# A change to a kernel

A Trainium2 kernel in Tile. Each change is traced through the code before it is run; then its result is given, and at the end why.

## The inputs

From the reference program:

~~~python
D_MODEL = 1024
BATCH = 1
SEQ = 512
DEPTH = 2
CHUNK = 128
N_MIXERS = 2
N_SGU_LAYERS = (DEPTH + 1) // 2
N_RET_LAYERS = DEPTH // 2
EPS = 1e-6
SGU_WIDTH = D_MODEL
SGU_GROUPS = 8
SGU_GROUP_DIM = SGU_WIDTH // SGU_GROUPS
RET_HEADS = 4
RET_QK_DIM = D_MODEL // RET_HEADS
RET_V_DIM = 2 * D_MODEL // RET_HEADS
RET_QK_WIDTH = RET_HEADS * RET_QK_DIM
RET_V_WIDTH = RET_HEADS * RET_V_DIM
RET_IN_WIDTH = 2 * RET_QK_WIDTH + 2 * RET_V_WIDTH
ROPE_BASE = 10000.0
FFN_HIDDEN = -(-8 * D_MODEL // (3 * 256)) * 256
kernel_name = "hybrid_sgu_retention_trunk"
_drawn_inputs = setup_inputs
def setup_inputs(seed: int = 0) -> dict:
    key = jax.random.key(seed)
    ks = jax.random.split(key, 16)
    f32 = jnp.float32
    def nrm(k, shape, scale):
        return jax.random.normal(k, shape, f32) * scale
    na, nb = N_SGU_LAYERS, N_RET_LAYERS
    x = jax.random.normal(ks[0], (BATCH, SEQ, D_MODEL), f32)
    positions = jnp.broadcast_to(jnp.arange(SEQ, dtype=jnp.int32), (BATCH, SEQ))
    return {
        "x": x,
        "positions": positions,
        "mix_norm_g": 1.0 + nrm(ks[1], (DEPTH, D_MODEL), 0.02),
        "ffn_norm_g": 1.0 + nrm(ks[2], (DEPTH, D_MODEL), 0.02),
        "final_norm_g": 1.0 + nrm(ks[3], (D_MODEL,), 0.02),
        "sgu_w_in": nrm(ks[4], (na, D_MODEL, 2 * SGU_WIDTH), D_MODEL ** -0.5),
        "sgu_w_s": nrm(ks[5], (na, SGU_GROUPS, CHUNK, CHUNK), CHUNK ** -0.5),
        "sgu_b_s": 1.0 + nrm(ks[6], (na, SGU_GROUPS, CHUNK), 0.02),
        "sgu_ln_g": 1.0 + nrm(ks[7], (na, SGU_WIDTH), 0.02),
        "sgu_ln_b": nrm(ks[8], (na, SGU_WIDTH), 0.02),
        "sgu_w_out": nrm(ks[9], (na, SGU_WIDTH, D_MODEL), SGU_WIDTH ** -0.5),
        "ret_w_in": nrm(ks[10], (nb, D_MODEL, RET_IN_WIDTH), D_MODEL ** -0.5),
        "ret_gn_g": 1.0 + nrm(ks[11], (nb, RET_V_WIDTH), 0.02),
        "ret_w_out": nrm(ks[12], (nb, RET_V_WIDTH, D_MODEL), RET_V_WIDTH ** -0.5),
        "ffn_w_gu": nrm(ks[13], (DEPTH, D_MODEL, 2 * FFN_HIDDEN), D_MODEL ** -0.5),
        "ffn_w_down": nrm(ks[14], (DEPTH, FFN_HIDDEN, D_MODEL), FFN_HIDDEN ** -0.5),
    }
def setup_inputs(seed=0):
    import zlib
    import numpy as np
    out = dict(_drawn_inputs(seed))
    spreads = {}
    factors = {'ffn_norm_g': 2.939,
     'final_norm_g': 3.003,
     'sgu_b_s': 3.881,
     'sgu_ln_g': 5.808,
     'sgu_ln_b': 6.458,
     'ret_gn_g': 7.015}
    for name, (base, spread) in spreads.items():
        noise = np.random.default_rng([zlib.crc32(name.encode()), seed]).standard_normal(out[name].shape)
        drawn = base * np.exp(spread * noise) if base else spread * noise
        out[name] = __import__('jax').numpy.asarray(drawn.astype(out[name].dtype))
    for name, factor in factors.items():
        out[name] = (out[name] * factor).astype(out[name].dtype)
    return out
~~~

## The kernel

This version passes the check below. Parts that the changes do not touch are left out, as marked.

~~~python
from contextlib import ExitStack
import concourse.bass as bass
import concourse.tile as tile
from concourse import mybir
from concourse.masks import make_identity
from concourse._compat import with_exitstack
F32 = mybir.dt.float32
F32R = mybir.dt.float32r
I32 = mybir.dt.int32
AF = mybir.ActivationFunctionType
ALU = mybir.AluOpType
PSUM = bass.MemoryType.PSUM
P = 128
T = 512
D = 1024
NC = T // P
KD = D // P
FF = 2816
KF = FF // P
HEADS = 4
GROUPS = 8
WAKE = 5
PREP = 5
FETCH = 8
ADD = 8
STEP = 3
LOAD = 3
HIGH = 6
SUM = 7
N_GEN = 38
N_TMP = 5
L6 = 0
L4 = 0
EPS = 1e-6
INV2PI = 0.15915494309189535
TWOPI = 6.283185307179586
def inv2pi_parts():
    parts, rest, bit = [], INV2PI_EXACT, 14
    for _ in range(5):
        whole = rest >> (EXACT_BITS - bit)
        parts.append(float(whole) * 2.0 ** -bit)
        rest -= whole << (EXACT_BITS - bit)
        bit += 12
    return parts
EXACT_BITS = 96
INV2PI_EXACT = 0x28BE60DB9391054A7F09D5F4
class Job:
    def __init__(self, run, steps=(), work=True):
        self.run, self.steps, self.work = run, list(steps), work
class Chain:
    going = []
    def __init__(self, *steps):
        self.steps = list(steps)
        self.step()
        Chain.going.append(self)
    def step(self):
        if self.steps:
            self.steps.pop(0)()
    def finish(self):
        while self.steps:
            self.step()
    @staticmethod
    def all_step():
        going, Chain.going = Chain.going, []
        for c in going:
            c.step()
        Chain.going = [c for c in going + Chain.going if c.steps]
def pipeline(jobs):
    weighted = [j for j in jobs if j.steps]
    leads = sorted({n for j in weighted for n, _ in j.steps})
    at = dict.fromkeys(leads, 0)
    done = 0
    for job in jobs:
        for n in leads if done else leads[::-1]:
            while at[n] < min(len(weighted), done + n):
                for m, step in weighted[at[n]].steps:
                    if m == n:
                        step()
                at[n] += 1
        if job.steps:
            done += 1
        if job.work:
            Chain.all_step()
        job.run()
@with_exitstack
def trunk(ctx, tc, x, positions, mix_g, ffn_g, fin_g, sgu_w_in, sgu_w_s, sgu_b_s, sgu_ln_g, sgu_ln_b,
          sgu_w_out, ret_w_in, ret_gn_g, ret_w_out, ffn_w_gu, ffn_w_down, invf, decay, out):
    nc = tc.nc
    const = ctx.enter_context(tc.tile_pool(name="const", bufs=1))
    xpool = ctx.enter_context(tc.tile_pool(name="xpool", bufs=1))
    gen = ctx.enter_context(tc.tile_pool(name="gen", bufs=N_GEN))
    xp = ctx.enter_context(tc.tile_pool(name="xp", bufs=2))
    tmp = ctx.enter_context(tc.tile_pool(name="tmp", bufs=N_TMP))
    small = ctx.enter_context(tc.tile_pool(name="small", bufs=2))
    psp = ctx.enter_context(tc.tile_pool(name="psp", bufs=1, space=PSUM))
    W2 = 2 * T
    H = T // 2
    def G(name, dtype=F32, shape=(P, 2, T)):
        return gen.tile(list(shape), dtype, tag="g", name=name)
    def XT(name, shape=(P, KD, T)):
        return xp.tile(list(shape), F32R, tag="x", name=name)
    def TMP(name):
        return tmp.tile([P, T], F32, tag="t", name=name)
    ps_free = [0, 1, 2, 3]
    ps_held = []
    def PS(name, shape=(P, 2, T)):
        s = ps_free.pop(0)
        t = psp.tile(list(shape), F32, tag=f"ps{s}", name=name)
        ps_held.append((t, s))
        return t
    def done(*tiles):
        for t in tiles:
            i = next(i for i, (u, _) in enumerate(ps_held) if u is t)
            ps_free.append(ps_held.pop(i)[1])
    def f32(t):
        return t.bitcast(F32)
    jobs = []
    def then(fn, work=False):
        jobs.append(Job(fn, work=work))
    late = []
    def late_one():
        if late:
            late.pop(0)()
    ident = const.tile([P, P], F32, name="ident")
    make_identity(nc, ident)
    ones = const.tile([P, P], F32, name="ones")
    nc.gpsimd.memset(ones, 1.0)
    eps = const.tile([P, 1], F32, name="eps")
    nc.gpsimd.memset(eps, EPS)
    onesr = const.tile([P, P], F32R, name="onesr")
    nc.vector.tensor_copy(onesr, ones)
    nc.scalar.activation(const.tile([P, 1], F32, name="first"), ones[:, 0:1], AF.Gelu_apprx_tanh)
    wake = PS("wake")
    for _ in range(WAKE):
        nc.tensor.matmul(wake[:, 0, 0:P], ones, ones, start=True, stop=True)
    done(wake)
    rows_in = {}
    def load_rows(queue, name, *srcs):
        n = sum(w.shape[0] * w.shape[1] for w in srcs) // P
        rows_in[name] = const.tile([n, P], F32, name=f"{name}_rows")
        r = 0
        for w in srcs:
            k = w.shape[0] * w.shape[1] // P
            queue.dma_start(rows_in[name][r:r + k], w.rearrange("l (m p) -> (l m) p", p=P))
            r += k
    def rows_to_cols(name):
        n = rows_in[name].shape[0]
        ps = PS(f"{name}_ps")
        nc.tensor.transpose(ps[:, 0, 0:n], rows_in[name], ident[0:n, 0:n])
        cols = const.tile([P, n], F32, name=f"{name}_cols")
        nc.vector.tensor_copy(cols, ps[:, 0, 0:n])
        done(ps)
        return lambda m: cols[:, m:m + 1]
    def fetch_tile(name, w, k0, nk, slices):
        wr = G(f"wr_{name}")
        c = 0
        for c0, n in slices:
            src = w[k0 * P:(k0 + nk) * P, c0:c0 + n].rearrange("(a p) n -> p a n", p=P)
            nc.sync.dma_start(wr[:, 0:nk, c:c + n], src)
            c += n
        return wr
    def halves(src, name, nk=2, cols=None):
        wh, wl = G(f"wh_{name}", F32R), G(f"wl_{name}", F32R)
        h, l, s = wh[:, 0:nk, :], wl[:, 0:nk, :], src[:, 0:nk, :]
        def high():
            if cols is None:
                nc.scalar.activation(h, s, AF.Copy)
            else:
                for a in range(nk):
                    nc.scalar.activation(h[:, a, :], s[:, a, :], AF.Copy, scale=cols[a])
        def low():
            if cols is None:
                nc.vector.tensor_tensor(l, s, f32(h), ALU.subtract)
            else:
                for a in range(nk):
                    nc.vector.scalar_tensor_tensor(l[:, a, :], s[:, a, :], cols[a], f32(h[:, a, :]), ALU.mult, ALU.subtract)
        return (wh, wl), high, low
    class Weights:
        def __init__(self, name, w, k0, slices, col_of=None):
            self.name, self.w, self.k0, self.slices = name, w, k0, slices
            self.cols = None if col_of is None else [col_of(k0 + a) for a in range(2)]
        def fetch(self):
            self.raw = fetch_tile(self.name, self.w, self.k0, 2, self.slices)
        def high(self):
            (self.h, self.l), high, self.low = halves(self.raw, self.name, 2, self.cols)
            high()
        def job(self, run):
            return Job(run, [(FETCH, self.fetch), (HIGH, self.high), (PREP, lambda: self.low())])
    def three(o, ah, al, bh, bl, start, stop):
        nc.tensor.matmul(o, ah, bh, start=start, stop=False, skip_group_check=True)
        nc.tensor.matmul(o, ah, bl, start=False, stop=False, skip_group_check=True)
        nc.tensor.matmul(o, al, bh, start=False, stop=stop, skip_group_check=True)
    xn = {}
    X = xpool.tile([P, NC, D], F32, name="X")
    def project_t(name, w, slices, evac, col_of=None, halves=False, mid=None):
        ws = [Weights(f"{name}_{kp}", w, 2 * kp, slices, col_of) for kp in range(KD // 2)]
        ps = []
        def run(kp, t0, t1):
            if not ps:
                ps.extend(PS(f"ps_{name}_{i}") for i in range(2))
            for m in range(4):
                o = ps[m // 2][:, m % 2, t0:t1]
                for a in range(2):
                    k = 2 * kp + a
                    sl = slice(m * P, (m + 1) * P)
                    first = k == 0 and (t1 == T)
                    three(o, ws[kp].h[:, a, sl], ws[kp].l[:, a, sl], xn["h"][:, k, t0:t1], xn["l"][:, k, t0:t1],
                          first, k == KD - 1)
        for kp in range(KD // 2):
            if halves:
                jobs.append(ws[kp].job(lambda kp=kp: run(kp, H, T)))
                if kp in (0, 2):
                    then(late_one)
            else:
                jobs.append(ws[kp].job(lambda kp=kp: run(kp, 0, T)))
            if mid and kp in mid:
                then(mid[kp])
        rest = []
        if halves:
            for kp in range(KD // 2):
                rest.append(Job(lambda kp=kp: run(kp, 0, H)))
                if mid and ("h", kp) in mid:
                    rest.append(Job(mid["h", kp], work=False))
        rest.append(Job(lambda: (evac(ps), done(*ps)), work=False))
        if not halves:
            jobs.extend(rest)
        return rest
    def project_n(name, w, slices, evac, col_of=None):
        ws = [Weights(f"{name}_{kp}", w, 2 * kp, slices, col_of) for kp in range(KD // 2)]
        ps = []
        def run(kp):
            if not ps:
                ps.extend(PS(f"ps_{name}_{i}") for i in range(2))
            for c in range(NC):
                natural_step(ps[c // 2][:, c % 2, :], c, kp, (ws[kp].h, ws[kp].l))
        for kp in range(KD // 2):
            jobs.append(ws[kp].job(lambda kp=kp: run(kp)))
        then(lambda: (evac(ps), done(*ps)))
    def natural_step(o, c, kp, w):
        wh, wl = w
        for a in range(2):
            k = 2 * kp + a
            sl = slice(c * P, (c + 1) * P)
            three(o, xn["h"][:, k, sl], xn["l"][:, k, sl], wh[:, a, :], wl[:, a, :], k == 0, k == KD - 1)
    ORDER = ("P1", "P7", "P6", "Q4", "P5", "P2", "P3")
    LATER = ("P1", "P7", "P6", "P2", "P5", "Q4", "P3")
    BLOCKS = {"P1": ("11",), "P7": ("22", "12"), "P6": ("22", "12", "11"), "Q4": ("22", "12", "11", "21"),
              "P5": ("12", "11"), "P2": ("21",), "P3": ("22",)}
    FROM = {"P6": "P7", "Q4": "P6"}
    def seven(name, w, groups, c1, c2, A, evac, mid=None, look=3, turned=False, order=ORDER, dma=(), onto=(),
              between=()):
        later = {"P6": L6, "Q4": L4} if "P6" in onto else {}
        steps = [(g, s, min(2, len(up) - s)) for g, (up, low) in enumerate(groups) for s in range(0, len(up), 2)]
        chain = {"P1": "X", "P7": "Y", "P6": "X", "Q4": "Y", "P5": "X", "P2": "Z", "P3": "X"}
        asks = [(p, g) for p in order for g in range(len(groups))]
        raw = {}
        parts = {}
        acc = {}
        def source(b, g, s, nk):
            k0 = groups[g][int(b[0]) - 1][s]
            c0 = (c1, c2)[int(b[1]) - 1]
            return w[k0 * P:(k0 + nk) * P, c0:c0 + T].rearrange("(a p) n -> p a n", p=P)
        def load(p, b, g, s, nk):
            raw[p, b, g, s] = G(f"wr_{name}_{p}{b}_{g}_{s}")
            nc.sync.dma_start(raw[p, b, g, s][:, 0:nk, :], source(b, g, s, nk))
        def add(p, b, g, s, nk):
            nc.gpsimd.dma_start(raw[p, 0, g, s][:, 0:nk, :], source(b, g, s, nk), accum_op=ALU.add)
        def fetch(p, g, s, nk):
            bs = BLOCKS[p]
            def first():
                load(p, bs[0], g, s, nk)
                raw[p, 0, g, s] = raw[p, bs[0], g, s]
            def second(b):
                return lambda: load(p, b, g, s, nk)
            if p in dma:
                n = len(bs) - 1
                return [(ADD + STEP * (n - 1) + LOAD, first)] + [
                    (ADD + STEP * (n - 1 - i), lambda b=b: add(p, b, g, s, nk)) for i, b in enumerate(bs[1:])]
            if p in FROM:
                return [(FETCH, second("21"))] if p == "Q4" and p not in onto else []
            if p == "P5":
                return [(FETCH, first)]
            return [(FETCH, first)] + [(FETCH, second(b)) for b in bs[1:]]
        def prepare(p, g, s, nk):
            lows = {}
            def plus(a, b):
                a, b = raw[a][:, 0:nk, :], raw[b][:, 0:nk, :]
                nc.vector.tensor_tensor(a, a, b, ALU.add)
            def total():
                if p in FROM:
                    raw[p, 0, g, s] = raw[FROM[p], 0, g, s]
                if p == "P7":
                    plus((p, 0, g, s), (p, "12", g, s))
                elif p == "P5":
                    plus((p, 0, g, s), ("P1", "11", g, s))
                elif p == "P6" and p not in onto:
                    plus((p, 0, g, s), ("P1", "11", g, s))
                elif p == "Q4" and p not in onto:
                    plus((p, 0, g, s), (p, "21", g, s))
            def high():
                parts[p, g, s], high_, lows[0] = halves(raw[p, 0, g, s], f"{name}_{p}_{g}_{s}", nk)
                high_()
            def low():
                lows[0]()
                for q in onto:
                    if FROM[q] == p:
                        add(p, BLOCKS[q][-1], g, s, nk)
            return ([] if p in dma else [(SUM, total)]) + [(HIGH, high), (PREP, low)]
        opens = ("P1", "P7", "P2")
        closes = ("Q4", "P2", "P3")
        chain = {"P1": "X", "P7": "Y", "P6": "X", "Q4": "Y", "P5": "X", "P2": "Z", "P3": "X"}
        def matmuls(p, g, s, nk, c):
            o = acc[chain[p]]
            ah, al = A(p, g)
            wh, wl = parts[p, g, s]
            cs = slice(c * P, (c + 1) * P)
            first = p in opens and (g, s) == steps[0][0:2]
            last = p in closes and (g, s, nk) == steps[-1]
            if not turned:
                for a in range(nk):
                    three(o[:, c, :], ah[:, s + a, cs], al[:, s + a, cs], wh[:, a, :], wl[:, a, :],
                          first and a == 0, last and a == nk - 1)
                return
            for m in (2 * c, 2 * c + 1):
                ms = slice(m * P, (m + 1) * P)
                for a in range(nk):
                    three(o[:, m, :], wh[:, a, ms], wl[:, a, ms], ah[:, s + a, :], al[:, s + a, :],
                          first and a == 0 and m == 2 * c, last and a == nk - 1)
        def run(i):
            p, (g, s, nk) = order[i // len(steps)], steps[i % len(steps)]
            if p in opens and i % len(steps) == 0:
                acc[chain[p]] = PS(f"{chain[p]}_{name}", (P, 4, H) if turned else (P, 2, T))
            if s == 0:
                j = asks.index((p, g))
                for q in asks[j:j + look]:
                    A(*q, ask=True)
            n = i % len(steps)
            if p != order[-1]:
                for c in range(2):
                    matmuls(p, g, s, nk, c)
                if n == len(steps) - 1:
                    evac(p, acc, None)
                    if p in closes:
                        done(acc[chain[p]])
            elif n < len(steps) - 2:
                for c in range(2):
                    matmuls(p, g, s, nk, c)
            elif n == len(steps) - 1:
                for c in range(2):
                    for st_ in steps[-2:]:
                        matmuls(p, *st_, c)
                    evac(p, acc, c)
                done(acc["X"])
            if mid and (p, n) in mid:
                mid[p, n]()
        for i in range(len(order) * len(steps)):
            p, st_ = order[i // len(steps)], steps[i % len(steps)]
            jobs.append(Job(lambda i=i: run(i), [(n - later.get(p, 0), step) for n, step in fetch(p, *st_) + prepare(p, *st_)]))
            if p == order[0] and i % len(steps) == len(steps) - 1:
                jobs.extend(between)
    def rows(k0, n):
        return [(list(range(k0, k0 + n // 2)), list(range(k0 + n // 2, k0 + n)))]
    def combos(name, quarter, sizes):
        made = {}
        sums = {}
        def new(n, g, dtype=F32):
            return G(f"{name}_{n}_{g}", dtype, (P, 4, H))[:, 0:sizes[g], :]
        def summed(n, g, a, b, op, dst=None):
            sums[n, g] = new(n, g) if dst is None else sums[dst, g]
            nc.vector.tensor_tensor(sums[n, g], a, b, op)
        def A(p, g, ask=False):
            if (p, g) not in made:
                sign = -1.0 if p in ("P5", "P3") else 1.0
                h, l = new(f"{p}h", g, F32R), new(f"{p}l", g, F32R)
                def src():
                    if p in ("P1", "Q4", "P2"):
                        return quarter(g, *{"P1": (0, 0), "Q4": (1, 1), "P2": (0, 1)}[p])
                    return sums[{"P7": "S3", "P6": "S2", "P5": "S1", "P3": "S2"}[p], g]
                def total():
                    if p == "P7":
                        summed("S3", g, quarter(g, 0, 0), quarter(g, 1, 0), ALU.subtract)
                    elif p == "P6":
                        summed("S1", g, quarter(g, 1, 0), quarter(g, 1, 1), ALU.subtract)
                        summed("S2", g, sums["S1", g], quarter(g, 0, 0), ALU.subtract)
                    elif p == "P3":
                        summed("S4", g, sums["S2", g], quarter(g, 0, 1), ALU.add, "S2")
                def high():
                    nc.scalar.activation(h, src(), AF.Copy, scale=sign)
                def low():
                    if sign == 1.0:
                        nc.vector.tensor_tensor(l, src(), f32(h), ALU.subtract)
                    else:
                        nc.vector.scalar_tensor_tensor(l, src(), sign, f32(h), ALU.mult, ALU.subtract)
                made[p, g] = Chain(*([total] if p in ("P7", "P6", "P3") else []), high, low), (h, l)
            chain, hl = made[p, g]
            if not ask:
                chain.finish()
            return hl
        return A
    def into_x(name, w, groups, A, ready=None, mid=None, look=3, halves=(0, 1)):
        norm = chunk_norm(name, ready) if ready else None
        def plus(i, j, ps, op, cs=(0, 1)):
            c0 = 2 * halves[i]
            q = X[:, c0 + cs[0]:c0 + cs[-1] + 1, j * T:(j + 1) * T]
            nc.vector.tensor_tensor(q, q, ps[:, cs[0]:cs[-1] + 1, :], op)
        def evac(p, acc, c):
            if p == "P1":
                t, q = G(f"s1_{name}"), X[:, 2 * halves[0]:2 * halves[0] + 2, 0:T]
                Chain(lambda: nc.scalar.activation(t, acc["X"], AF.Copy), lambda: nc.vector.tensor_tensor(q, q, t, ALU.add))
            elif p == "P7":
                plus(1, 1, acc["Y"], ALU.subtract)
            elif p == "P6":
                plus(1, 0, acc["X"], ALU.add)
            elif p == "Q4":
                plus(1, 0, acc["Y"], ALU.add)
                if norm:
                    norm(3, 0)
                    norm(2, 0)
            elif p == "P5" and norm:
                for k in (1, 0):
                    plus(1, 1, acc["X"], ALU.subtract, (k,))
                    norm(2 + k, 1)
            elif p == "P5":
                plus(1, 1, acc["X"], ALU.subtract)
            elif p == "P2":
                plus(0, 0, acc["Z"], ALU.add)
                if norm:
                    norm(0, 0)
                    norm(1, 0)
            elif norm:
                plus(0, 1, acc["X"], ALU.subtract, (c,))
                norm(c, 1)
            elif c == 1:
                plus(0, 1, acc["X"], ALU.subtract)
        mid = dict(mid or {})
        n = sum((len(up) + 1) // 2 for up, low in groups)
        if norm:
            for at in (("P2", n - 2), ("P2", n - 1)):
                mid[at] = late_one
        if n > 2:
            seven(name, w, groups, 0, T, A, evac, mid, look, dma=("P7",), onto=("P6", "Q4"))
        else:
            seven(name, w, groups, 0, T, A, evac, mid, look, order=LATER, dma=("P7", "P5"), onto=("Q4",))
    def last_rows(name, w, raws, ready, mid=None):
        where = [(r, a) for r, (get, ks) in enumerate(raws) for a in range(len(ks))]
        tiles = [k for get, ks in raws for k in ks]
        kt = len(where)
        hl = {}
        ps = {}
        def left(r, i):
            if (r, i) not in hl:
                get, ks = raws[r]
                h, l = (G(f"{name}_{q}{r}_{i}", F32R, (P, 4, H))[:, 0:len(ks), :] for q in "hl")
                src = get(i)[:, 0:len(ks), :]
                nc.scalar.activation(h, src, AF.Copy)
                nc.vector.tensor_tensor(l, src, f32(h), ALU.subtract)
                hl[r, i] = h, l
            return hl[r, i]
        ws = {(kp, j): Weights(f"{name}_{kp}_{j}", w, tiles[2 * kp], ((j * T, T),), None)
              for kp in range(kt // 2) for j in range(2)}
        def step(kp, j, c):
            if c not in ps:
                ps[c] = PS(f"ps_{name}_{c}")
            for a in range(2):
                k = 2 * kp + a
                r, i = where[k]
                h, l = left(r, c // 2)
                cs = slice((c % 2) * P, (c % 2 + 1) * P)
                wt = ws[kp, j]
                three(ps[c][:, j, :], h[:, i, cs], l[:, i, cs], wt.h[:, a, :], wt.l[:, a, :], k == 0, k == kt - 1)
        n_all = kt // 2 - 2
        for kp in range(n_all):
            for j in range(2):
                t = ws[kp, j]
                jobs.append(t.job(lambda kp=kp, j=j: [step(kp, j, c) for c in (3, 2, 1, 0)]))
                if mid and (kp, j) in mid:
                    then(mid[kp, j])
        norm = chunk_norm(name, ready)
        def chunk(c, kps, js):
            for j in js:
                for kp in kps:
                    step(kp, j, c)
        def add(c, j=None):
            if j is None:
                nc.vector.tensor_tensor(X[:, c, :], X[:, c, :], ps[c].rearrange("p j n -> p (j n)"), ALU.add)
            else:
                xj = X[:, c, j * T:(j + 1) * T]
                nc.vector.tensor_tensor(xj, xj, ps[c][:, j, :], ALU.add)
            if c > 0 or j == 1:
                done(ps[c])
            norm(c, j)
        def start(kp, j):
            left(where[2 * kp][0], 1)
            step(kp, j, 3)
            left(where[2 * kp][0], 0)
        ends = list(range(n_all, kt // 2))
        for j in range(2):
            for kp in ends:
                t = ws[kp, j]
                jobs.append(t.job(lambda kp=kp, j=j: start(kp, j)))
        then(lambda: add(3))
        for c in (2, 1, 0):
            then(lambda c=c: chunk(c, ends, (0,)), True)
            if c == 0:
                then(lambda: add(0, 0))
            if c < 2:
                then(late_one)
            then(lambda c=c: chunk(c, ends, (1,)), True)
            then(lambda c=c: add(c, 1 if c == 0 else None))
    def rsqrt_cols(src, n, scale, name):
        def new(q, bufs=2):
            return small.tile([P, n], F32, tag=f"{q}{n}", name=f"{q}_{name}", bufs=bufs)
        a = new("ra")
        nc.vector.tensor_scalar(a, src, scale, EPS, ALU.mult, ALU.add)
        i = small.tile([P, n], I32, tag=f"ri{n}", name=f"ri_{name}", bufs=2)
        nc.vector.tensor_scalar(i, a.bitcast(I32), 1, None, ALU.logical_shift_right)
        y = new("ry", 4)
        nc.vector.tensor_scalar(y.bitcast(I32), i, -1.0, float(0x5F3759DF), ALU.mult, ALU.add)
        for s in range(3):
            t, u, z = new("rt"), new("ru"), new("ry", 4)
            nc.vector.tensor_tensor(t, y, y, ALU.mult)
            nc.vector.scalar_tensor_tensor(u, t, -0.5, a, ALU.mult, ALU.mult)
            nc.vector.scalar_tensor_tensor(z, u, 1.5, y, ALU.add, ALU.mult)
            y = z
        return y
    def rows_of(cols, dst, name):
        ch = small.tile([P, NC], F32R, tag="ch", name=f"ch_{name}")
        nc.vector.tensor_copy(ch, cols)
        cl = small.tile([P, NC], F32R, tag="cl", name=f"cl_{name}")
        nc.vector.tensor_tensor(cl, cols, f32(ch), ALU.subtract)
        ps = PS(f"rp_{name}")
        for i, part in enumerate((ch, cl)):
            dg = tmp.tile([P, NC, P], F32R, tag="t", name=f"dg{i}_{name}")
            nc.vector.tensor_tensor(
                dg, ident[:, None, :].to_broadcast([P, NC, P]), f32(part)[:, :, None].to_broadcast([P, NC, P]), ALU.mult)
            nc.tensor.matmul(ps[:, 0, :], onesr, dg.rearrange("p c t -> p (c t)"), start=(i == 0), stop=(i == 1))
        nc.vector.tensor_copy(dst, ps[:, 0, :])
        done(ps)
    def gain_tile(name, g):
        t = G(name, F32, (P, D))
        nc.sync.dma_start(t, g.to_broadcast([P, D]))
        return t
    def chunk_norm(name, ready):
        ss = small.tile([P, NC], F32, tag="ss", name=f"ss_{name}")
        part = small.tile([P, 2 * NC], F32, tag="ss0", name=f"ss0_{name}")
        def norm(c, j=None):
            if j is None:
                sq = G(f"sq_{name}_{c}", F32, (P, D))
                nc.scalar.activation(sq, X[:, c, :], AF.Square, accum_out=ss[:, c:c + 1])
            else:
                sq = TMP(f"sq_{name}_{c}_{j}")
                both = part[:, 2 * c:2 * c + 2]
                nc.scalar.activation(sq, X[:, c, j * T:(j + 1) * T], AF.Square, accum_out=both[:, j:j + 1])
                if j == 0:
                    return
                nc.vector.tensor_tensor(ss[:, c:c + 1], both[:, 0:1], both[:, 1:2], ALU.add)
            ready(c, norm_factor(ss[:, c:c + 1], D, f"{name}_{c}"))
        return norm
    def norm_factor(ss, n, name):
        k = ss.shape[1]
        a, root, r, t, u, z = (small.tile([P, k], F32, tag=f"nf{k}{i}", name=f"nf{i}_{name}", bufs=4) for i in range(6))
        nc.scalar.activation(root, ss, AF.Sqrt, scale=1.0 / n, bias=eps)
        nc.vector.tensor_scalar(a, ss, 1.0 / n, EPS, ALU.mult, ALU.add)
        nc.vector.reciprocal(r, root)
        nc.vector.tensor_tensor(t, r, a, ALU.mult)
        nc.vector.tensor_tensor(t, t, r, ALU.mult)
        nc.vector.tensor_scalar(u, t, -0.5, 1.5, ALU.mult, ALU.add)
        nc.vector.tensor_tensor(z, u, r, ALU.mult)
        return z
    def turn(c, src, name):
        ps = PS(f"xT_{name}_{c}", (P, KD, P))
        for k in range(KD):
            nc.tensor.transpose(ps[:, k, :], src[:, k * P:(k + 1) * P], ident)
        if xn.get("name") != name:
            xn.update(name=name, h=XT(f"XH_{name}"), l=XT(f"XL_{name}"))
        cs = slice(c * P, (c + 1) * P)
        nc.scalar.activation(xn["h"][:, :, cs], ps, AF.Copy)
        nc.vector.tensor_tensor(xn["l"][:, :, cs], ps, f32(xn["h"][:, :, cs]), ALU.subtract)
        return ps
    def normed(name, g, more=None):
        gt = []
        def ready(c, r):
            if not gt:
                gt.append(gain_tile(f"g_{name}", g))
            xs = G(f"xs_{name}_{c}", F32, (P, D))
            nc.vector.scalar_tensor_tensor(xs, X[:, c, :], r, gt[0], ALU.mult, ALU.mult)
            def turn_late():
                with tc.high_priority():
                    ps = turn(c, xs, name)
                    if more is not None:
                        more(c, ps)
                done(ps)
            late.append(turn_late)
        return ready
    XR = {}
    def raw_copy(name):
        def copy(c, ps):
            if (name, c // 2) not in XR:
                XR[name, c // 2] = [G(f"xr_{name}_{c // 2}_{j}", F32, (P, 4, H)) for j in range(2)]
            cs = slice((c % 2) * P, (c % 2 + 1) * P)
            for j in range(2):
                nc.scalar.activation(XR[name, c // 2][j][:, :, cs], ps[:, 4 * j:4 * j + 4, :], AF.Copy)
        return copy
    def xA(name):
        made = {}
        def qr(i, j):
            return XR[name, 1 - i][j]
        s1 = []
        def A(p, g=0, ask=False):
            if p in ("P1", "P2", "Q4"):
                i, j = {"P1": (1, 0), "P2": (1, 1), "Q4": (0, 1)}[p]
                return tuple(xn[q][:, 4 * j:4 * j + 4, i * H:(i + 1) * H] for q in "hl")
            if p not in made:
                sign = -1.0 if p in ("P5", "P3") else 1.0
                h, l = (G(f"x{p}{q}_{name}", F32R, (P, 4, H)) for q in "hl")
                if p == "P6":
                    A("P5")
                elif p == "P3":
                    A("P6")
                s = G(f"x{p}_{name}", F32, (P, 4, H)) if p in ("P7", "P5") else s1[0]
                if p == "P5":
                    s1.append(s)
                def total():
                    a, b, op = {"P7": (qr(0, 0), qr(1, 0), ALU.subtract), "P5": (qr(1, 0), qr(1, 1), ALU.subtract),
                                "P6": (s, qr(0, 0), ALU.subtract), "P3": (s, qr(0, 1), ALU.add)}[p]
                    nc.vector.tensor_tensor(s, a, b, op)
                def high():
                    nc.scalar.activation(h, s, AF.Copy, scale=sign)
                def low():
                    nc.vector.scalar_tensor_tensor(l, s, sign, f32(h), ALU.mult, ALU.subtract)
                made[p] = Chain(total, high, low), (h, l)
            chain, hl = made[p]
            if not ask:
                chain.finish()
            return hl
        return A
    fin = []
    def finish(c, r):
        if not fin:
            fin.append(gain_tile("g_fin", fin_g[None, :]))
        for j in range(2):
            js = slice(j * T, (j + 1) * T)
            o = TMP(f"o{c}_{j}")
            nc.vector.scalar_tensor_tensor(o, X[:, c, js], r, fin[0][:, js], ALU.mult, ALU.mult)
            nc.sync.dma_start(out[c * P:(c + 1) * P, js], o)
    ss2 = small.tile([P, NC], F32, tag="ss2", name="ss2", bufs=1)
    w_in = sgu_w_in[0]
    def load_x(c):
        for j in range(2):
            nc.sync.dma_start(X[:, c, j * T:(j + 1) * T], x[c * P:(c + 1) * P, j * T:(j + 1) * T])
    def square_in(c):
        sq = G(f"xq{c}", F32, (P, D))
        if c == 0:
            nc.vector.scalar_tensor_tensor(sq, X[:, c, :], 1.0, X[:, c, :], ALU.mult, ALU.mult, accum_out=ss2[:, c:c + 1])
        else:
            nc.scalar.activation(sq, X[:, c, :], AF.Square, accum_out=ss2[:, c:c + 1])
# ... lines 657 to 675 left out
        for kp in range(i + 1):
# ... lines 677 to 682 left out
    st = [small.tile([P, 2, nc.vector.BN_STATS_DIM], F32, tag=f"bn{c}", name=f"bn{c}", bufs=1) for c in range(NC)]
    def activate_v(j, ps):
        for i in range(2):
            v[i][j] = G(f"v{i}_{j}")
            for a in range(2):
                c = 2 * i + a
                nc.scalar.activation(v[i][j][:, a, :], ps[i][:, a, :], AF.Gelu_apprx_tanh, scale=rc[:, c:c + 1])
                nc.vector.bn_stats(st[c][:, j, :], v[i][j][:, a, :])
    then(lambda: (activate_v(0, vps), done(*vps)))
    cos_t = [None]
    sin_t = [None]
    CS = const.tile([P, 2, T], F32, name="CS")
    def rotary_tables():
        pos = tmp.tile([P, T], I32, tag="t", name="pos")
        nc.sync.dma_start(pos, positions.to_broadcast([P, T]))
        inv = const.tile([P, 1], F32, name="inv")
# ... lines 699 to 710 left out
        def frac(t, o):
            n_terms[0] += 1
            n = tmp.tile([P, T], I32, tag="t", name=f"turn{n_terms[0]}")
            nc.vector.tensor_copy(n, t)
            nc.vector.tensor_tensor(o, t, n, ALU.subtract)
            return o
        def times(t, part, plus=None):
            n_terms[0] += 1
            o = TMP(f"turns{n_terms[0]}")
            if plus is None:
                nc.vector.tensor_scalar(o, t, part, None, ALU.mult)
            else:
                nc.vector.scalar_tensor_tensor(o, t, part, plus, ALU.mult, ALU.add)
            return o
# ... lines 725 to 744 left out
    def gn_col(m):
        return gain_col(m)
    def lng_col(g):
        return gain_col(16 + g)
    def lnb_col(g):
        return gain_col(24 + g)
# ... lines 751 to 755 left out
    R = G("R0")[:, 0, :]
    def prepare_mix():
        ps = PS("wsT", (P, GROUPS, P))
        for g in range(GROUPS):
            nc.tensor.transpose(ps[:, g, :], wsn[:, g, :], ident)
        nc.vector.tensor_copy(wst, ps)
        done(ps)
        nc.gpsimd.affine_select(
            out=wst, in_=wst, compare_op=ALU.is_ge, fill=0.0, base=0,
            pattern=[[0, GROUPS], [1, P]], channel_multiplier=-1)
    def prepare_bias():
        ps = PS("rowsum", (P, GROUPS, P))
        for j in range(2):
            nc.tensor.matmul(ps[:, 4 * j:4 * j + 4, :], ones, wst[:, 4 * j:4 * j + 4, :], start=True, stop=True)
        for g in range(GROUPS):
            nc.vector.scalar_tensor_tensor(add_b[:, g, :], ps[:, g, :], lnb_col(g), add_b[:, g, :], ALU.mult, ALU.add)
        done(ps)
    def normalize_v():
        mv = small.tile([P, NC, 2], F32, tag="mv", name="mv", bufs=1)
        for c in range(NC):
            nc.vector.bn_aggr(mv[:, c, :], st[c].rearrange("p j s -> p (j s)"))
        rs = rsqrt_cols(mv[:, :, 1], NC, 1.0, "ln")
        for j in range(2):
            for c in range(NC):
                vc = v[c // 2][j][:, c % 2, :]
                nc.vector.tensor_scalar(vc, vc, mv[:, c, 0:1], rs[:, c:c + 1], ALU.subtract, ALU.mult)
    def after_v1(ps):
        rows_of(rc, R, "n0")
        activate_v(1, ps)
        normalize_v()
        prepare_mix()
    rotary = rotary_tables()
    def turn_tables():
        next(rotary, None)
# ... lines 790 to 792 left out
    def gate_u(j, ps):
        yq[j] = [G(f"y{j}_{i}", F32, (P, 4, H)) for i in range(2)]
        for i in range(4):
            g = 4 * j + i
            t = TMP(f"ur{g}")
            nc.vector.tensor_tensor(t, ps[i // 2][:, i % 2, :], R, ALU.mult)
            u = TMP(f"u{g}")
            nc.scalar.activation(u, t, AF.Gelu_apprx_tanh)
            for h in range(2):
                hs = slice(h * H, (h + 1) * H)
                nc.vector.tensor_tensor(yq[j][h][:, i, :], u[:, hs], mx[g // 2][:, g % 2, hs], ALU.mult)
# ... lines 804 to 823 left out
    def feed_forward(l, ready):
# ... lines 825 to 829 left out
        def hidden(u, i):
            gates[u].finish()
            return hq[u][i]
        xparts = xA(f"f{l}")
        def first_evac(ps):
            sl = G(f"silu{l}_l")
            nc.scalar.activation(sl, ps[0], AF.Silu)
            e = G(f"hf{l}")
            nc.vector.tensor_tensor(e, sl, ps[1], ALU.mult)
            first.append(e)
        def gather():
            he.extend([[G(f"he{l}_{a}_{i}", F32, (P, 4, H)) for i in range(2)] for a in range(2)])
            for a in range(2):
                for i in range(2):
                    nc.scalar.activation(he[a][i][:, 2, :], first[0][:, a, i * H:(i + 1) * H], AF.Copy)
        def unit(u, mid=None, between=()):
            st_ = {}
            def copy(key, src):
                st_[key] = G(f"{key}_{l}_{u}", F32, (P, 4, H))
                nc.scalar.activation(st_[key], src, AF.Copy)
            def product(i, r, g, parts):
                for ms, part in parts:
                    dst = he[part][i][:, 0:2, :] if u == 4 else hq[u][i][:, ms, :]
                    nc.vector.scalar_tensor_tensor(dst, r[:, ms, :], -1.0, g[:, ms, :], ALU.mult, ALU.mult)
            def evac(p, acc, c):
# ... lines 855 to 871 left out
                elif p == "P3":
                    product(1, acc["X"], st_["s1"], [(slice(2 * c, 2 * c + 2), c)])
            seven(f"gu{l}_{u}", w, rows(0, KD), u * T, FF + u * T, xparts, evac, mid, turned=True, order=LATER, dma=("P7",), onto=("Q4",),
                  between=between)
        t = [list(range(4 * u, 4 * u + 4)) for u in range(5)]
        A = [combos(f"h{l}_0", lambda g, i, j: hidden(j, 1 - i), (4,)),
             combos(f"h{l}_1", lambda g, i, j: he[j][i][:, 0:3, :] if g else hidden(2 + j, i), (4, 3))]
        rest = project_t(f"gl{l}", w, ((20 * P, 2 * P), (FF + 20 * P, 2 * P)), first_evac, halves=True,
                  mid={("h", 0): lambda: xparts("P5", ask=True), ("h", 1): lambda: xparts("P7", ask=True), ("h", 2): lambda: xparts("P6", ask=True),
                       ("h", 3): lambda: xparts("P3", ask=True)})
        unit(0, between=rest)
        unit(1, {("P2", 1): lambda: A[0]("P1", 0, ask=True), ("P5", 0): lambda: A[0]("P7", 0, ask=True), ("P3", 1): lambda: A[0]("P6", 0, ask=True)})
        into_x(f"dn{l}_0", ffn_w_down[l], [(t[0], t[1])], A[0], halves=(1, 0))
        unit(2, {**{(p, 0): turn_tables for p in LATER}, ("P3", 1): turn_tables} if l == 0 else None)
        unit(3)
        unit(4, {("P2", 1): lambda: A[1]("P1", 0, ask=True), ("P5", 0): lambda: A[1]("P7", 0, ask=True), ("P3", 1): lambda: A[1]("P6", 0, ask=True)})
        into_x(f"dn{l}_1", ffn_w_down[l], [(t[2], t[3]), ([16, 17, 20], [18, 19, 21])], A[1], ready, look=5)
    feed_forward(0, normed("r", mix_g[1:2], raw_copy("r")))
    xparts = xA("r")
    rw = ret_w_in[0]
    zq = [[None, None] for _ in range(HEADS)]
    def rotate(ps, name):
        cb = CS[:, 0:1, :].to_broadcast([P, 2, T])
        sb = CS[:, 1:2, :].to_broadcast([P, 2, T])
        tc_, ts_ = G(f"tc_{name}"), G(f"ts_{name}")
        nc.vector.tensor_tensor(tc_, ps, cb, ALU.mult)
        nc.vector.tensor_tensor(ts_, ps, sb, ALU.mult)
        def rest():
            nc.vector.tensor_tensor(tc_[:, 0, :], tc_[:, 0, :], ts_[:, 1, :], ALU.subtract)
            nc.vector.tensor_tensor(tc_[:, 1, :], tc_[:, 1, :], ts_[:, 0, :], ALU.add)
        h, l = G(f"{name}h", F32R), G(f"{name}l", F32R)
        return (h, l), (rest, lambda: nc.scalar.activation(h, tc_, AF.Copy),
                        lambda: nc.vector.tensor_tensor(l, tc_, f32(h), ALU.subtract))
    OFF = (0, 512, 0, 896)
    def head(hd):
        st_ = {}
        ready = []
        def after_qk(ps):
            dec = TMP(f"dec{hd}")
            nc.sync.dma_start(dec, decay[hd])
            q, k = rotate(ps[0], f"q{hd}"), rotate(ps[1], f"k{hd}")
            st_["qk"] = [dec, q, k]
        def rotated(i):
            hl, steps = st_["qk"][1 + i]
            st_["qk"][1 + i] = hl, Chain(*steps)
        def ready_to_score():
            st_["s"] = [(G(f"{n}{hd}", F32R, (P, W2)), const.tile([P, H], F32R, tag=n, name=f"{n}2_{hd}")) for n in ("sh", "sl")]
# ... lines 919 to 965 left out
        def values():
# ... lines 967 to 969 left out
            ss = small.tile([P, NC], F32, tag="oss", name=f"oss{hd}")
# ... lines 971 to 987 left out
        def turn_z():
            for i in (1, 0):
                zq[hd][i] = G(f"z{hd}_{i}", F32, (P, 4, H))
                ps = PS(f"zT{hd}_{i}", (P, 4, H))
                for m in range(4):
                    for a in range(2):
                        nc.tensor.transpose(ps[:, m, a * P:(a + 1) * P], st_["g", i][:, a, m * P:(m + 1) * P], ident)
                for m in range(4):
                    nc.scalar.activation(zq[hd][i][:, m, :], ps[:, m, :], AF.Copy, scale=gn_col(4 * hd + m))
                done(ps)
        def first(mid):
            return project_t(f"qk{hd}", rw, ((hd * 256, 256), (D + hd * 256, 256)), after_qk, halves=(hd == 0), mid=mid)
        def second(mid=None, between=()):
            seven(f"vg{hd}", rw, rows(0, KD), 2 * D + hd * T, 4 * D + hd * T, xparts, evac,
                  {("P7", 0) if hd == 0 else ("P1", 1): lambda: rotated(0), ("P7", 1): lambda: rotated(1),
                   ("P2", 1): lambda: (ready_to_score(), scores(0), scores(1)),
                   ("P5", 1): lambda: (scores(2), scores(3)), **(mid or {})}, order=LATER, dma=("P7", "P5"), onto=("Q4",),
                  between=between)
            if hd < 3:
                then(values)
        return first, second, turn_z, values
    outA = combos("z", lambda g, i, j: zq[2 * g + j][i], (4, 4))
# ... lines 1010 to 1021 left out
    feed_forward(1, finish)
    pipeline(jobs)
_INS = ["x", "positions", "mix_norm_g", "ffn_norm_g", "final_norm_g", "sgu_w_in", "sgu_w_s", "sgu_b_s", "sgu_ln_g",
        "sgu_ln_b", "sgu_w_out", "ret_w_in", "ret_gn_g", "ret_w_out", "ffn_w_gu", "ffn_w_down"]
def _constants():
    import numpy as np
    half = 128
    invf = (1.0 / (10000.0 ** (np.arange(half) / half))).astype(np.float32).reshape(half, 1)
    log_gamma = np.log1p(-(2.0 ** (-5.0 - np.arange(HEADS)))).astype(np.float32).astype(np.float64)
    diff = (np.arange(T)[None, :] - np.arange(P)[:, None]).astype(np.float64)
    table = np.where(diff >= 0, np.exp(log_gamma[:, None, None] * np.maximum(diff, 0.0)), 0.0) / 16.0
    return {"invf": invf, "decay": table.astype(np.float32)}
def kernel(**inputs):
# ... lines 1035 to 1042 left out
    args = [nc.dram_tensor(n, a.shape, mybir.dt.from_np(a.dtype), kind="ExternalInput").ap() for n, a in arrays.items()]
    args.append(nc.dram_tensor("out_0", (T, D), F32, kind="ExternalOutput").ap())
# ... lines 1045 to 1049 left out
~~~

## The check

Each version is built for the chip and then run in the instruction-level simulator with its race detector on. The run must end, and the outputs must be finite and agree with the reference within bounds. A version can fail by a data race, a semaphore race, a deadlock, NaN or inf, wrong values, a read of memory that it has not written, or a refusal by the build. The simulator fills memory that was never written with NaN and refuses most reads of bytes that still belong to an earlier tile. Tile gives a tile its slot at its first write; tiles of one tag take their slots in the order in which the code first writes them, while other ready work may be reordered; a deadlock over slots is found when the kernel is built.

## Change 1, to the kernel above

~~~diff
--- before.py
+++ after.py
@@ -31,6 +31,7 @@
 N_TMP = 5
 L6 = 0
 L4 = 0
+KP0 = 2
 EPS = 1e-6
 INV2PI = 0.15915494309189535
 TWOPI = 6.283185307179586
@@ -209,7 +210,7 @@
         for kp in range(KD // 2):
             if halves:
                 jobs.append(ws[kp].job(lambda kp=kp: run(kp, H, T)))
-                if kp in (0, 2):
+                if kp == KP0:
                     then(late_one)
             else:
                 jobs.append(ws[kp].job(lambda kp=kp: run(kp, 0, T)))
@@ -356,8 +357,11 @@
         for i in range(len(order) * len(steps)):
             p, st_ = order[i // len(steps)], steps[i % len(steps)]
             jobs.append(Job(lambda i=i: run(i), [(n - later.get(p, 0), step) for n, step in fetch(p, *st_) + prepare(p, *st_)]))
-            if p == order[0] and i % len(steps) == len(steps) - 1:
-                jobs.extend(between)
+            if between and p == order[0]:
+                if i == 0:
+                    then(late_one)
+                if i == len(steps) - 1:
+                    jobs.extend(between)
     def rows(k0, n):
         return [(list(range(k0, k0 + n // 2)), list(range(k0 + n // 2, k0 + n)))]
     def combos(name, quarter, sizes):
~~~

### Trace

1. The diff, hunk by hunk.
   - `KP0 = 2` is a new module constant, and no buffer is touched.
   - In `project_t` with `halves`, `if kp in (0, 2)` becomes `if kp == KP0`. One of two `late_one` jobs goes. Each such job runs a `turn_late`: a PSUM `ps*` tile, columns of `xn`, and columns of `XR`.
   - In `seven`, when `between` is non-empty, a `late_one` is queued after job i = 0 of the first product. `between` itself still follows the last step of that product.

2. What is in `late` when the first feed-forward starts? Each `ready(c, r)` appends one `turn_late`.
   - In `last_rows`, order 3, 2, 1, 0: `add(3)` and `add(2)` append two. The `late_one` under `c < 2` pops 3, then 2. `add(1)` and `add(0, 1)` leave [1, 0].
   - In `into_x` with norm, P5 appends 3 and 2, and the two P2 mids pop them. P3 then leaves [0, 1].
   - The line that joins the mixer to `feed_forward(0)` is left out. By either route two turns remain, both of chunks 0 and 1, which are columns 0:256.

3. Job order around unit 0, where KD // 2 = 4.
   - Before: run(0, H, T), late, run(1), run(2), late, run(3), P1 i=0, P1 i=1, rest.
   - After: run(0), run(1), run(2), late (first turn), run(3), P1 i=0, late (second turn), P1 i=1, rest.
   - `rows(0, KD)` gives one group, ([0..3], [4..7]), so `steps` = (0,0,2), (0,2,2) and `len(steps)` is 2. `LATER[0]` is "P1", so the new branch fires at i = 0 and `between` is appended at i = 1.

4. Do the matmuls see columns too early? `run(kp, H, T)` reads `xn` columns 256:512, chunks 2 and 3, already turned. P1 takes i, j = (1, 0), so `xn[q][:, 0:4, 256:512]`, also chunks 2 and 3. `rest` reads 0:256, after both turns. These reads are covered.

5. Does the second turn find a PSUM slot? `ps_gl` holds two of four and `acc["X"]` holds a third. `turn` pops the fourth, and `done(ps)` gives it back. The list does not run empty.

6. What else does P1's job i = 0 issue? With s == 0, j = `asks.index(("P1", 0))` = 0, and `for q in asks[j:j + look]: A(*q, ask=True)` covers P1, P7 and P6, since `look=3` and `unit` passes no other value. `A` is `xparts`, from `xA`.
   - For P7, `made[p] = Chain(total, high, low), (h, l)`. The constructor of `Chain` calls `self.step()`, so `total` is issued at once, and `ask=True` does not defer it.
   - P7's `total` is `(qr(0, 0), qr(1, 0), ALU.subtract)`. `qr(1, 0)` is `XR[name, 0][0]`, the raw quarter of chunks 0 and 1, read over its whole [128, 4, 256].

7. Who writes `XR[name, 0][0]`? Only `copy(c, ps)` in `raw_copy`, called as `more(c, ps)` inside `turn_late`. It writes `cs = slice((c % 2) * P, (c % 2 + 1) * P)`, 128 of the 256 columns per chunk. The dictionary entry is made by the first of the two turns, so there is no KeyError. At P1 i = 0 only one half has been written. The other comes with the `late_one` queued after that job.

8. Could an earlier request have built P7, or could Tile move the read later? The `("h", n)` mids sit in `rest`, after P1 i = 1. The `pipeline` steps prepare weights only. The write follows the read in code order, so dependency tracking gives a write-after-read edge: the copy waits for the subtraction. No schedule puts the copy first.
   - P6 adds to it: `A("P5")` without `ask` builds and finishes P5, whose `total` reads `qr(1, 0)` and `qr(1, 1)`, both from `XR[name, 0]`.

9. What do the missing 128 columns hold? The tile is from `gen`, tag "g", 38 rotating slots. By this point the slot has probably been used, so the bytes belong to an earlier tile; otherwise they are NaN fill. The simulator stops at either read.

10. Remaining places. The pending `xs` tile stays live longer, and its transposes now follow P1's first matmuls in the code. That leaves one `gen` slot fewer for a short while. A slot cycle is conceivable, but no printed line shows one. Head 0 uses the same `halves` path; its joining lines are left out. `feed_forward`'s norm call is also partly left out, but `qr` can only be fed through `raw_copy`.

11. Weighing: the half-written `XR[name, 0]` read by P7's `total` at unit 0, P1, i = 0 is certain on every schedule and comes in the first feed-forward. A slot deadlock at build is only possible. The forecast is a refused read of unwritten or stale tile bytes.

Verdict before the run: it reads memory that it has not written, or goes out of bounds (chance of passing: 5 in 100).

### Result

The version read memory that it had not written, or went out of bounds.

~~~text
RuntimeError: Attempt to read data for sbuf tensor xr_f0_0_0_1442 (id: 242) accessed memory that's potentially conflicting with
  - wh_so_2_0_894 (line 100, id: 148)
~~~

## Trying a fix

Steps 6 and 7 found it: tensor `xr_f0_0_0` is `XR["f0", 0][0]`, which P7's `total` reads at P1 i = 0; its unwritten columns still conflict with `wh_so_2_0`. The repair holds P7 and P6 back until the turn queued after that job.

~~~diff
--- before.py
+++ after.py
@@ -334,5 +334,5 @@
             if s == 0:
                 j = asks.index((p, g))
-                for q in asks[j:j + look]:
+                for q in asks[j:j + (1 if between and i == 0 else look)]:
                     A(*q, ask=True)
             n = i % len(steps)
~~~

At i = 0 only P1 is requested, and it reads chunks 2 and 3 of `xn`. The `("h", n)` mids in `rest`, after the second turn, build P5, P7, P6 and P3. Eight `gen` tiles start later while one `xs` lives longer, so slot pressure should not rise. The changed order of `gen` and PSUM tiles could still deadlock, and head 0 rests on left-out joining lines, but both risks look small. Chance of passing: 85 in 100.

The patched version passed the check.

The pass bears out the cause: with P7 and P6 no longer requested at i = 0, the refused read is gone and no second fault shows. The patched version was not run on a chip. It cures the fault and keeps both turns at their later places, giving up only the early start of the P7, P5 and P6 sums in that gap. Head 0 is likely covered by the same line, though its joining lines are left out. No other printed place needs mending. The try counts one `xs` that lives longer; both do, against the passing kernel: the first turn moves from after `run(0)` to after `run(2)`, the second from after `run(2)` to after P1 i = 0, so one more is pending at any point in between.

## Why change 1 failed

The deciding rule is in the code: a sum that is requested is issued at once, because `Chain` steps in its constructor, and `ask=True` only skips `finish`. Whatever a request issues at once therefore needs the parts that it reads to be written earlier in the code.

In the passing kernel `if kp in (0, 2)` ran both turns before P1, so each `look` request found its quarters complete.

A chip would be harmed too (not run): `made` keeps the sum, so P7's matmuls would use another tile's data.

The trace in hindsight. The forecast was right. Steps 6 and 7 decided it, and both hold. Step 2 left the route into `feed_forward(0)` open because those lines are left out; the name `wh_so_2_0` fits the `Weights` naming of `last_rows`, so chunk 1 was likely turned first and columns 0:128 were missing. Step 9 left stale bytes or NaN fill open; the message settles it as an earlier tile. The slot deadlock of steps 10 and 11 did not come first: this version was built and reached the read. The patched version, with the same queue positions for the turns, passed.

To carry over. When a deferred producer is moved behind a job, list everything that job issues ahead of need, here the `look` requests whose first step runs on construction, and check that every part of a tile that they read is already written.
